# A change to a kernel

A Trainium2 kernel in raw Bass. Each change is traced through the code before it is run; then its result is given, and at the end why.

## The inputs

From the reference program:

~~~python
D_MODEL = 1024
BATCH = 1
SEQ = 128
DEPTH = 2
DEC_BATCH = 1
DEC_SEQ = 1024
PAST_LEN = 128
GRID_W = 64
CHUNK = 64
EPS = 1e-6
HEAD_DIM = 64
D_MIX = D_MODEL
HG_W = D_MIX // 4
SSD_W = D_MIX // 2
RET_W = D_MIX - HG_W - SSD_W
HG_HEADS = HG_W // HEAD_DIM
HG_DK = HEAD_DIM
HG_DV = HEAD_DIM
SSD_HEADS = SSD_W // HEAD_DIM
SSD_P = HEAD_DIM
SSD_N = 64
SSD_GROUPS = 2
SSD_CONV = 3
SSD_CONV_CH = SSD_W + 2 * SSD_GROUPS * SSD_N
RET_HEADS = RET_W // HEAD_DIM
RET_DK = HEAD_DIM
RET_DV = HEAD_DIM
RET_BWD_OFFSET = 0.5
ROPE_BASE = 10000.0
HG_COLS = 5 * HG_W
SSD_COLS = SSD_W + SSD_CONV_CH + 2 * SSD_HEADS
RET_COLS = 4 * RET_W
D_IN = HG_COLS + SSD_COLS + RET_COLS
N_EXPERTS = 16
EC_CAPACITY_FACTOR = 2
D_EXPERT = 512
kernel_name = "hybrid_diffusion_ctx_prefix_step"
_drawn_inputs = setup_inputs
def setup_inputs(seed: int = 0) -> dict:
    key = jax.random.key(seed)
    ks = iter(jax.random.split(key, 32))
    f32 = jnp.float32
    def nrm(shape, scale):
        return jax.random.normal(next(ks), shape, f32) * scale
    L, D = DEPTH, D_MODEL
    dt0 = jnp.exp(jax.random.uniform(next(ks), (L, 2, SSD_HEADS), f32, math.log(1e-3), math.log(1e-1)))
    a0 = jax.random.uniform(next(ks), (L, 2, SSD_HEADS), f32, 1.0, 16.0)
    return {
        "x_prompt": nrm((BATCH, SEQ, D), 1.0),
        "x_sample": nrm((DEC_BATCH, DEC_SEQ, D), 1.0),
        "state_hgrn": nrm((DEC_BATCH, L, 2, HG_HEADS, HG_DK, HG_DV), 0.5),
        "state_ssd": nrm((DEC_BATCH, L, 2, SSD_HEADS, SSD_N, SSD_P), 0.5),
        "state_ret": nrm((DEC_BATCH, L, 2, RET_HEADS, RET_DK, RET_DV), 0.5),
        "c": nrm((DEC_BATCH, D), 1.0),
        "c_ctx": nrm((D,), 1.0),
        "norm1_g": 1.0 + nrm((L, D), 0.02),
        "norm2_g": 1.0 + nrm((L, D), 0.02),
        "final_g": 1.0 + nrm((D,), 0.02),
        "w_ada": nrm((L, D, 6 * D), D ** -0.5),
        "b_ada": nrm((L, 6 * D), 0.02),
        "w_in": nrm((L, D, D_IN), D ** -0.5),
        "w_out": nrm((L, D_MIX, D), D_MIX ** -0.5),
        "hg_lb": nrm((L, 2, HG_W), 1.0),
        "hg_norm_g": 1.0 + nrm((L, HG_W), 0.02),
        "ssd_conv_w": nrm((L, SSD_CONV, SSD_CONV_CH), SSD_CONV ** -0.5),
        "ssd_conv_b": nrm((L, SSD_CONV_CH), 0.02),
        "ssd_dt_bias": dt0 + jnp.log(-jnp.expm1(-dt0)),
        "ssd_a_log": jnp.log(a0),
        "ssd_d": 1.0 + nrm((L, SSD_HEADS), 0.1),
        "ssd_norm_g": 1.0 + nrm((L, SSD_W), 0.02),
        "ret_norm_g": 1.0 + nrm((L, RET_W), 0.02),
        "w_router": nrm((L, D, N_EXPERTS), D ** -0.5),
        "w_gate": nrm((L, N_EXPERTS, D, D_EXPERT), D ** -0.5),
        "w_up": nrm((L, N_EXPERTS, D, D_EXPERT), D ** -0.5),
        "w_down": nrm((L, N_EXPERTS, D_EXPERT, D), D_EXPERT ** -0.5),
    }
def setup_inputs(seed=0):
    import zlib
    import numpy as np
    out = dict(_drawn_inputs(seed))
    spreads = {}
    factors = {'state_hgrn': 8.0,
     'state_ret': 2.705,
     'final_g': 7.878,
     'hg_norm_g': 13.807,
     'ssd_norm_g': 8.226,
     'ret_norm_g': 14.285,
     'norm2_g': 2.903}
    for name, (base, spread) in spreads.items():
        noise = np.random.default_rng([zlib.crc32(name.encode()), seed]).standard_normal(out[name].shape)
        drawn = base * np.exp(spread * noise) if base else spread * noise
        out[name] = jnp.asarray(drawn.astype(out[name].dtype))
    for name, factor in factors.items():
        out[name] = (out[name] * factor).astype(out[name].dtype)
    return out
~~~

## The kernel

This version passes the check below. Parts that the changes do not touch are left out, as marked.

~~~python
import math
from contextlib import ExitStack
import numpy as np
import concourse.bass as bass
from concourse import mybir
F32 = mybir.dt.float32
U8 = mybir.dt.uint8
U32 = mybir.dt.uint32
ALU = mybir.AluOpType
ACT = mybir.ActivationFunctionType
AX = mybir.AxisListType.X
P = 128
D = 1024
DC = D // P
# ... lines 15 to 18 left out
NT = T // P
# ... lines 20 to 24 left out
NE = 16
# ... lines 26 to 30 left out
A_EARLY = 2 * D
M_STEP = 2 * D // (NT - 1)
# ... lines 33 to 36 left out
C_ID, C_ONE = 0, 128
C_TRI = 256
# ... lines 39 to 45 stand in the diff
C_N = C_SIN + NT * 64
HB, RB, SB = (6, 0), (0, 2), (2, 4)
def shape_constants():
# ... lines 49 to 56 left out
    for lev in range(NL):
        half = P >> (lev + 1)
        mid = t // (2 * half) * 2 * half + half
        masks[:, lev] = (r // (2 * half) == t // (2 * half)) & ((r < mid) != (t < mid))
    for d in range(2):
        for h in range(4):
            lg = math.log1p(-(2.0 ** (-5.0 - 0.5 * d - h)))
            c[:, C_RM + h * P:C_RM + (h + 1) * P] += np.exp(lg * np.abs(t - r)) * ((r <= t) if d == 0 else (r >= t))
# ... lines 65 to 71 left out
    for tile in range(NT):
        tok = np.arange(P) + (tile - 1) * P
        ang = np.concatenate([(tok // GRID_W)[:, None] * inv, (tok % GRID_W)[:, None] * inv], 1)
        co, si = (np.cos(ang), np.sin(ang)) if tile else (np.ones_like(ang), np.zeros_like(ang))
# ... lines 76 to 82 stand in the diff
    def __init__(self, k, start=1):
        self.k, self.start = k, start
    def by(self, n, i=None):
        return n * self.k + ((i - self.k if i is not None else 0) + self.start)
    def before(self, n):
        return n * self.k + (1 - self.k)
def trunk(nc, x_prompt, x_sample, state_hgrn, state_ssd, state_ret, c, c_ctx, norm1_g, norm2_g, final_g,
# ... lines 90 to 93 left out
    with ctx:
# ... lines 95 to 104 left out
        cst = sb("cst", [P, C_N])
        lev_mask = sb("lev_mask", [P, NL, P], U8)
        ident = cst[:, C_ID:C_ID + P]
        ones = cst[:, C_ONE:C_ONE + P]
        tri = cst[:, C_TRI:C_TRI + 4 * P].rearrange("p (j t) -> p j t", j=4)
# ... lines 110 to 117 left out
        scale2 = sb("scale2", [P, NT, DC])
        shift2 = sb("shift2", [P, NT, DC])
        head_row = sb("head_row", [P, 40])
        w_r = sb("w_r", [P, DC, NE])
# ... lines 122 to 124 left out
        dtee = sb("dtee", [P, NT, 16])
        etot = sb("etot", [P, NT, 16])
# ... lines 127 to 133 stand in the diff
            def take(*shape):
                n = int(np.prod(shape))
                assert at[0] + n <= WORK, (at[0], n, WORK)
                v = work[:, at[0]:at[0] + n]
                at[0] += n
                if len(shape) > 1:
                    names = "abcd"[:len(shape)]
                    v = v.rearrange(f"p ({' '.join(names)}) -> p {' '.join(names)}", **dict(zip(names, shape)))
                return v
            return take
        bank = ctx.enter_context(nc.psum_tensor("bank", [P, 8, 512], F32))
        signals, sem = {}, {}
        def by(name, n, i=None):
            return signals[name].by(n, i)
        def before(name, n):
            return signals[name].before(n)
        W_BLOCKS = {"A": [(W_Q, 512)], "B": [(W_F, 512)], "G": [(W_G, 256), (W_DT, 16)], "U": [(W_X, 768)],
                    "V": [(W_RV, 512)], "Z": [(W_Z, 512)], "K": [(W_RQ, 512)]}
        p_w, W_SEM = {}, {}
        take = carve()
# ... lines 154 to 167 left out
        gate_row = work[:, WORK - 4 * D:WORK].rearrange("p (a b c) -> p a b c", a=2, b=2)
        take = carve(DC * (512 + 512 + 272))
# ... lines 170 to 175 left out
        take = carve(W_END + 10 * (NT + 1) * HD)
        a_slab0 = [take(DC, 512) for _ in range(4)]
        take = carve()
# ... lines 179 to 183 left out
        take = carve(W_END)
# ... lines 185 to 191 left out
        take = carve(W_END + 10 * (NT + 1) * HD)
# ... lines 193 to 198 left out
        take = carve(S_END)
# ... lines 200 to 208 left out
        take = carve(S_END)
# ... lines 210 to 233 left out
        take = carve()
# ... lines 235 to 237 left out
        take = carve(DC * (512 + 512 + 272))
# ... lines 239 to 244 left out
        take = carve(S_END)
# ... lines 246 to 249 left out
        r_x1 = take(D)
        r_xn = take(D)
# ... lines 252 to 257 stand in the diff
        LISTS = 96
        e_wg = [take(DC, DE) for _ in range(2)]
# ... lines 260 to 285 left out
        take = carve()
# ... lines 287 to 293 left out
        def arrive(eng):
            eng.drain().then_inc(phase_end, 1)
        def barrier(eng, l, ph):
            arrive(eng)
            meet(eng, l, ph)
        def meet(eng, l, ph):
            eng.wait_ge(phase_end, (l * NPH + ph) * 5)
            eng.sem_inc(tick, 1)
        class Link:
            def __init__(self, eng, name, n):
                self.eng, self.name, self.n, self.i = eng, name, n, 0
            def __call__(self, ins, last=False, steps=1):
                self.i += steps
                ins.then_inc(sem[self.name], steps)
                if last:
                    assert self.i == signals[self.name].k, (self.name, self.i)
                else:
                    self.eng.wait_ge(sem[self.name], by(self.name, self.n, self.i))
                return ins
            def hold(self, ins):
                self(ins)
# ... lines 315 to 321 stand in the diff
            "h_lv": 8, "h_lc": 8, "h_dS": 2, "h_oe": 2, "h_qe": 1, "h_st": 48,
            "z_in": 16, "u_mm": 1, "u_ev": 1, "z_mm": 3, "z_eZ": 1, "z_eK": 1, "z_eV": 1, "z_st": 32,
            "l_dt": 18, "l_bex": 1, "l_dec0": 1,
            "l_cv": 4, "l_silu": 1, "l_rope": 4, "l_rkb": 1, "l_v": 2, "l_wt": 3, "l_sum": 36, "l_row": 16, "l_ex": 3, "l_T": 2, "l_ev3": 1,
            "l_ev4": 2, "l_BC": 1, "l_ar": 1, "l_pe": 1, "l_at": 2, "l_oS": 1, "l_oeR": 1, "l_oeS": 1,
            "l_dS": 4, "l_incA": 1, "l_incD": 2, "l_qe": 1, "l_qc": 1, "l_st": 48,
# ... lines 328 to 334 stand in the diff
            "e_xta": 1, "e_gu": 4, "e_sg": 4, "e_h": 4, "e_dn": 3, "e_y": 3, "e_sc": 16, "e_scp": 64,
        }
# ... lines 337 to 352 left out
        def halves(v, level, second):
            half = P >> (level + 1)
            lead = " ".join("xyz"[:len(v.shape) - 2])
            w = v.rearrange(f"p {lead} (n two i) -> p {lead} n two i", two=2, i=half)
            return w[(slice(None),) * (len(v.shape) - 1) + (slice(None), int(second), slice(None))]
        def crossed(pair, half, part=slice(0, P), c=slice(0, 2 * P)):
            v = pair[part]
            return bass.AP(v.tensor, v.offset + c.start, [list(v.ap[0]), [2 * half, (c.stop - c.start) // (2 * half)], [2 * P + half, 2], [1, half]])
        def opposite(tot, first, half):
            m = 2 * P // half
            v = tot[:, first:, :]
            return bass.AP(v.tensor, v.offset + 1, [list(v.ap[0]), [2, m // 2], [m - 1, 2], [0, half]])
        def tile_rows(t):
            return bass.ds(t * P, P)
        MIX = (0,) + tuple(range(NT - 1, 0, -1))
# ... lines 368 to 380 left out
        def _(sp):
# ... lines 382 to 387 left out
            def load_w_in(l, tags):
                for tag in tags:
                    o = 0
                    for c0, w in W_BLOCKS[tag]:
                        sp.dma_start(p_w[tag][:, :, o:o + w], w_in[l].rearrange("(c p) n -> p c n", p=P)[:, :, c0:c0 + w]).then_inc(sem[W_SEM[tag]], 16)
# ... lines 393 to 423 left out
            def load_slab(l, t, m, i):
# ... lines 425 to 429 left out
                c0 = A_EARLY + (2 * t + i) * M_STEP
                sp.dma_start(p_slab, w_ada[l].rearrange("(p c) n -> p c n", c=DC)[:, :, c0:c0 + M_STEP]).then_inc(sem["m_in"], 16)
# ... lines 432 to 465 left out
            def load_res(l, t, n):
                sp.wait_ge(sem["r_x1"], before("r_x1", n))
                sp.sem_inc(tick, 1)
                sp.dma_start(r_x, residual_rows(l, t)).then_inc(sem["r_x_in"], 16)
            def store_sum(t, n):
                sp.wait_ge(sem["r_x1"], by("r_x1", n))
                sp.sem_inc(tick, 1)
                sp.dma_start(x_d[tile_rows(t), :], r_x1).then_inc(sem["r_xst"], 16)
            def store_normed(t, n):
                sp.wait_ge(sem["r_xn"], by("r_xn", n))
                sp.sem_inc(tick, 1)
                sp.dma_start(xn_d[tile_rows(t), :], r_xn).then_inc(sem["r_nst"], 16)
# ... lines 478 to 495 left out
            def load_vectors(l):
# ... lines 497 to 506 left out
                sp.dma_start(w_r[:, :, :], w_router[l].rearrange("(c p) e -> p c e", p=P)).then_inc(sem["a_rows_in"], 16)
# ... lines 508 to 514 left out
            sp.dma_start(cst[:, :], const_f).then_inc(const_in, 16)
# ... lines 516 to 530 left out
            for l in range(DEPTH):
# ... lines 532 to 571 left out
                barrier(sp, l, 2)
# ... lines 573 to 603 left out
                barrier(sp, l, 3)
# ... lines 605 to 611 left out
                for j in range(1, NT):
                    n = l * NT + j + 1
                    load_res(l, MIX[j], n)
                    store_sum(MIX[j - 1], n - 1)
                    if j + 3 < NT:
                        load_mix(l, j + 3)
# ... lines 618 to 627 stand in the diff
                    for i in range(4):
                        load_early(nl, i)
# ... lines 630 to 632 left out
                meet(sp, l, 5)
# ... lines 634 to 646 left out
                barrier(sp, l, 6)
# ... lines 648 to 658 left out
        def _(pe):
            def turn(out, in_, k=P):
                return pe.transpose(out, in_, cst[0:k, C_ID:C_ID + k])
            def condition_rows(i, m):
                pe.wait_ge(sem["m_in"], by("m_in", m, 16 + 16 * i))
                c0 = 256 * i
                for ch in range(DC):
                    g = ch % 4
                    mm = pe.matmul(bank[32 * g:32 * g + 32, 2, c0:c0 + M_STEP], cond_wide[:, ch, :], p_slab[:, ch, :], start=(ch < 4), stop=(ch >= 4))
# ... lines 668 to 690 left out
            def turn_rows(n):
                pe.wait_ge(sem["e_xg"], by("e_xg", n))
                for q in range(2):
                    for i in range(4):
                        mm = turn(bank[:, q, i * P:(i + 1) * P], e_x[:, (4 * q + i) * P:(4 * q + i + 1) * P])
                    mm.then_inc(sem["e_xT"], 1)
                for ch in range(DC):
                    mm = turn(bank[:, 2, ch * CAP_P:(ch + 1) * CAP_P], e_xp[0:CAP_P, ch * P:(ch + 1) * P], CAP_P)
# ... lines 699 to 712 left out
            def down(n, m, p):
                pe.wait_ge(sem[f"e_d{p}"], by(f"e_d{p}", m))
                def token_rows(bk, c0):
                    for f in range(FC):
                        pe.wait_ge(sem["e_h"], by("e_h", n, f + 1))
                        mm = pe.matmul(bank[:, bk, :], e_h[:, f, 0:CAP_S], e_wd[p][:, f, c0:c0 + 512], start=(f == 0), stop=(f == FC - 1))
                    mm.then_inc(sem["e_dn"], 1)
                token_rows(3, 0)
                for f in range(FC):
                    for g in range(4):
                        mm = pe.matmul(bank[32 * g:32 * g + CAP_P, 6, 0:Q], e_h[:, f, CAP_S:], e_wd[p][:, f, Q * g:Q * (g + 1)],
                                       start=(f == 0), stop=(f == FC - 1))
                mm.then_inc(sem["e_dn"], 1)
                token_rows(7, 512)
            def inter(l, j):
                t, n, m = MIX[j], l * NT + j + 1, l * (NT - 1) + j
                name, k = set_of(l, j)
                pe.wait_ge(sem[name], k)
                if t + 1 < NT:
                    pe.wait_ge(sem["s_b"], by("s_b", l + 1, 2 * (NT - 1 - t)))
                pe.wait_ge(sem["r_o"], before("r_o", n))
                q = r_qe2[j % 2]
                for b in range(4):
                    for h in range(2):
                        for d, st in ((0, st_f[:, t]), (1, st_b[:, t + 1])):
                            mm = pe.matmul(bank[:, 7 * h, b * HD:(b + 1) * HD], q[rows(h), d * 4 + b, :], st[rows(h), (HB[d] if b < 2 else RB[d] - 2) + b, :],
                                           start=(d == 0), stop=(d == 1))
                mm.then_inc(sem["r_i1"], 1)
                for d, st in ((0, st_f[:, t]), (1, st_b[:, t + 1])):
                    for g in range(2):
                        mm = pe.matmul(bank[:, 1 + g, d * 256:(d + 1) * 256], q[rows(g), 8, :], st[rows(g), SB[d]:SB[d] + 4, :], start=True, stop=True)
                mm.then_inc(sem["r_i2"], 1)
            def turn_y(n):
                pe.wait_ge(sem["r_y"], by("r_y", n))
                pe.wait_ge(sem["r_yt"], before("r_yt", n))
                for half in range(2):
                    for i in range(4):
                        ch = half * 4 + i
                        mm = turn(bank[:, 3 + half, i * P:(i + 1) * P], r_y[:, ch * P:(ch + 1) * P])
                    mm.then_inc(sem["r_yT"], 1)
            def project(n, half):
                pe.wait_ge(sem["r_yt"], by("r_yt", n))
                pe.wait_ge(sem["r_gy"], before("r_gy", n))
# ... lines 756 to 773 stand in the diff
            def early_columns(l):
                _, slabs, er = early_buffers(l)
                def columns(i):
                    pe.wait_ge(sem["a_er"], by("a_er", l + 1, i + 1))
                    for b in range(4):
                        mm = pe.matmul(bank[:, 7, 8 * i + 2 * b:][:, 0:2], er[:, i, b * P:(b + 1) * P], cst[:, C_PICK:C_PICK + 2], start=True, stop=True)
# ... lines 780 to 792 left out
            for l in range(DEPTH):
# ... lines 794 to 797 left out
                barrier(pe, l, 1)
# ... lines 799 to 809 left out
                for t in range(NT):
# ... lines 811 to 837 left out
                    def grams(i):
                        bk, half = 4 if i % 2 == 0 else 6, 1 << (i - 1) if i else 0
# ... lines 840 to 904 left out
                barrier(pe, l, 2)
# ... lines 906 to 917 left out
                pe.matmul(bank[:, 4, 0:144], ones, la_all[:, :, :], start=True, stop=True).then_inc(sem["l_sum"], 1)
# ... lines 919 to 922 left out
                turn(bank[0:NT * 16 - P, 5, P:2 * P], sums[:, P:NT * 16]).then_inc(sem["l_sum"], 1)
# ... lines 924 to 928 left out
                for t in range(NT):
# ... lines 930 to 963 left out
                    for i in range(4):
                        for half in range(2):
                            mm = pe.matmul(bank[rows(half), 2, i * HD:(i + 1) * HD], l_rkb[:, i * P + half * HD:][:, :HD], l_rv[:, (i % 2) * P + half * HD:][:, :HD],
# ... lines 967 to 988 left out
                barrier(pe, l, 3)
                pe.wait_ge(sem["r_w_in"], by("r_w_in", nl))
                project(l * NT + 1, 0)
                inter(l, 1)
                project(l * NT + 1, 1)
                for i in range(4):
                    pe.wait_ge(sem["a_diag"], by("a_diag", nl, i + 1))
                    if i >= 2:
                        pe.wait_ge(sem["a_rowcp"], by("a_rowcp", nl, i - 1))
                    elif i == 1:
                        pe.wait_ge(sem["r_o"], by("r_o", l * NT + 2, 2))
                    for half in range(2):
                        mm = pe.matmul(bank[:, (3, 1)[i % 2] + half, :], ones, s_diag[i][:, 4 * half:4 * half + 4, :], start=True, stop=True)
                    mm.then_inc(sem["a_rowmm"], 1)
                pe.wait_ge(sem["a_rowcp"], by("a_rowcp", nl))
                inter(l, 2)
                for j in range(1, NT):
# ... lines 1006 to 1023 stand in the diff
                    mm = turn(bank[0:LISTS, 1, i * P:(i + 1) * P], k_lg[:, i, :])
                mm.then_inc(sem["k_aT"], 1)
# ... lines 1026 to 1029 left out
                for i in range(2):
                    mm = turn(bank[:, 0, i * LISTS:(i + 1) * LISTS], k_t[:, i, :], LISTS)
                mm.then_inc(sem["k_T"], 1)
                barrier(pe, l, 5)
# ... lines 1034 to 1045 left out
                barrier(pe, l, 6)
        @block.scalar
        def _(act):
            def ev(out, in_, func=ACT.Copy, **kw):
                return act.activation(out, in_, func, **kw)
# ... lines 1051 to 1059 left out
            def early(l):
# ... lines 1061 to 1067 left out
                ev(small[:, 40:56], head_row[:, 16:32], ACT.Exp).then_inc(act_once, 1)
            def square_x(n):
# ... lines 1070 to 1072 left out
                ev(p_xn, p_x, ACT.Square, accum_out=small[:, 0:1]).then_inc(sem["p_ss"], 1)
# ... lines 1074 to 1097 left out
            def tile_h(t, n, m):
# ... lines 1099 to 1112 left out
                def pack_keys(i):
                    half = 1 << (i - 1)
# ... lines 1115 to 1118 left out
                    ev(v, crossed(h_K, half)).then_inc(sem["h_kc"], 1)
# ... lines 1120 to 1196 left out
            def modulate_a(n):
                act.wait_ge(sem["e_xT"], by("e_xT", n, 2))
                act.wait_ge(sem["e_gu"], before("e_gu", n))
                for ch in range(4, DC):
                    last = ev(e_xt[:, ch, 0:CAP_S], bank[:, 1, (ch - 4) * P:(ch - 3) * P], ACT.Identity,
                              scale=scale2[:, 1, ch:ch + 1], bias=shift2[:, 1, ch:ch + 1])
# ... lines 1203 to 1208 left out
            def squares_o(l, j):
                n = l * NT + j + 1
                act.wait_ge(sem["r_o"], by("r_o", n))
                act.wait_ge(sem["r_red"], before("r_red", n))
                ev(r_sq, r_o2[j % 2], ACT.Square).then_inc(sem["r_sq"], 1)
            def take_yT(n):
                for half in range(2):
# ... lines 1216 to 1221 stand in the diff
                ev(r_junk, r_x1, ACT.Square, accum_out=small[:, 0:1]).then_inc(sem["r_ss"], 1)
            for l in range(DEPTH):
# ... lines 1224 to 1226 left out
                barrier(act, l, 1)
# ... lines 1228 to 1234 left out
                for tag in "UV":
                    c0, w = W_BLOCKS[tag][0][0], sum(w for _, w in W_BLOCKS[tag])
                    act.dma_start(p_w[tag], w_in[l].rearrange("(c p) n -> p c n", p=P)[:, :, c0:c0 + w]).then_inc(sem[W_SEM[tag]], 16)
# ... lines 1238 to 1240 left out
                barrier(act, l, 2)
# ... lines 1242 to 1263 left out
                barrier(act, l, 3)
# ... lines 1265 to 1267 left out
                for i in range(4):
                    act.wait_ge(sem["a_rowmm"], by("a_rowmm", nl, i + 1))
                    b0 = (3, 1)[i % 2]
                    ev(gate_row[:, i // 2, i % 2, :], bank[:, b0:b0 + 2, :].rearrange("p a b -> p (a b)")).then_inc(sem["a_rowcp"], 1)
                squares_o(l, 2)
                for j in range(1, NT):
# ... lines 1274 to 1282 stand in the diff
                act.wait_ge(sem["k_aT"], by("k_aT", nl))
                ev(aff_two[0], bank[0:LISTS, 1, :]).then_inc(sem["k_at"], 1)
                if nl < DEPTH:
                    early(nl)
                barrier(act, l, 5)
# ... lines 1288 to 1293 left out
                barrier(act, l, 6)
            for t in range(NT):
# ... lines 1296 to 1301 left out
                ev(f_junk, f_x[:, t], ACT.Square, accum_out=small[:, t:t + 1]).then_inc(sem["p_ss"], 1)
        @block.vector
        def _(dve):
            def tt(out, a, b, op=ALU.mult):
                return dve.tensor_tensor(out, a, b, op)
            def bc(v, n):
                return v.unsqueeze(len(v.shape)).broadcast_to(list(v.shape) + [n])
# ... lines 1309 to 1332 left out
            def early(l):
                dve.wait_ge(sem["a_used"], by("a_used", l + 1))
                dve.wait_ge(sem["a_vecs"], by("a_vecs", l + 1, 1))
                tt(mod[:, 0:16, :], bank[:, 7, 0:32].rearrange("p (a b) -> p a b", b=2), bc(vecs[:, 16:32], 2), ALU.add).then_inc(sem["a_vecs"], 1)
                dve.wait_ge(sem["a_vecs"], by("a_vecs", l + 1))
                spread(0, 0, scale1, shift1)
            def norm_x(n):
                dve.wait_ge(sem["p_rstd"], by("p_rstd", n))
                dve.wait_ge(sem["p_xT"], before("p_xT", n))
                dve.tensor_scalar(p_xn, p_x, small[:, 2:3], None, ALU.mult).then_inc(sem["p_xn"], 1)
# ... lines 1343 to 1367 left out
            def tile_h(t, n, m):
# ... lines 1369 to 1386 left out
                for i in range(8):
# ... lines 1388 to 1390 left out
                    if i:
                        half = 1 << (i - 1)
                        if i == 1:
                            dve.wait_ge(sem["h_kc"], by("h_kc", n, 1))
                        for pair, first in ((h_K, 1), (h_Q, 0)):
                            v = crossed(pair, half)
                            tt(v, v, opposite(h_tot[i - 1], first, half)).then_inc(sem["h_x"], 1)
# ... lines 1398 to 1437 left out
            def exponents(t, n):
# ... lines 1439 to 1441 left out
                tt(l_ex, l_row[:, 0], bc(l_sum[:, t, 0:8], P), ALU.subtract).then_inc(sem["l_ex"], 1)
                tt(l_row[:, 1], l_row[:, 1], bc(l_sum[:, t, 8:16], P), ALU.subtract).then_inc(sem["l_ex"], 1)
# ... lines 1444 to 1491 left out
            def modulate_d(n):
# ... lines 1493 to 1501 left out
                tt(e_xt[:, :, CAP_S:], e_xt[:, :, CAP_S:], bc(shift2[:, 0, :], CAP_P), ALU.add).then_inc(sem["e_xtd"], 1)
# ... lines 1503 to 1507 left out
            def weighted(e, n):
# ... lines 1509 to 1515 left out
                dve.scalar_tensor_tensor(out=e_y[:, 0:512], in0=bank[:, 3, :], scalar=e_g[:, 0:1],
                                         in1=gate_row[:, 1, 1, 0:512], op0=ALU.mult, op1=ALU.mult).then_inc(sem["e_y"], 1)
                dve.wait_ge(sem["e_dn"], by("e_dn", n, 2))
                dve.scalar_tensor_tensor(out=e_yp[:, 0:Q], in0=bank[:, 6, 0:Q], scalar=e_g[:, 1:2],
                                         in1=e_gq, op0=ALU.mult, op1=ALU.mult).then_inc(sem["e_y"], 1)
                dve.wait_ge(sem["e_dn"], by("e_dn", n))
                dve.scalar_tensor_tensor(out=e_y[:, 512:D], in0=bank[:, 7, :], scalar=e_g[:, 0:1],
                                         in1=gate_row[:, 1, 1, 512:D], op0=ALU.mult, op1=ALU.mult).then_inc(sem["e_y"], 1)
# ... lines 1524 to 1531 left out
            def diagonal(i, nl):
                k0 = 16 if i < 2 else 40
                tt(s_diag[i], ident.unsqueeze(1).broadcast_to([P, DC, P]), bc(mod[:, k0:k0 + 8, i % 2], P)).then_inc(sem["a_diag"], 1)
            def mix_states(l, j):
                t, n, m = MIX[j], l * NT + j + 1, l * (NT - 1) + j
                r_o = r_o2[j % 2]
# ... lines 1538 to 1549 left out
                o_s = r_o[:, 256:768]
                ln(tt(o_s, o_s, r_t1, ALU.add))
                ln(tt(o_s, o_s, r_t2, ALU.add))
            def mix_gate(l, j):
                n, r_o = l * NT + j + 1, r_o2[j % 2]
                name, k = set_of(l, j)
                dve.wait_ge(sem[name], k)
                ln = Link(dve, "r_o", n)
                ln.i = 4 if j else 0
                o_s, o_r = r_o[:, 256:768], r_o[:, 768:1024].rearrange("p (a b) -> p a b", b=HD)
                ln(tt(o_s, o_s, r_g2[j % 2][:, 0:512]), steps=1 if j else 5)
                ln(dve.tensor_reduce(small[:, 4:8], o_r, AX, ALU.add))
                ln(dve.tensor_scalar(small[:, 4:8], small[:, 4:8], -1.0 / HD, None, ALU.mult))
                ln(tt(o_r, o_r, bc(small[:, 4:8], HD), ALU.add), last=True)
            def sums(n):
                dve.wait_ge(sem["r_sq"], by("r_sq", n))
                dve.wait_ge(sem["r_var"], before("r_var", n))
                dve.tensor_reduce(small[:, 32:48], r_sq.rearrange("p (a b) -> p a b", b=HD), AX, ALU.add).then_inc(sem["r_red"], 1)
                dve.wait_ge(sem["r_red"], by("r_red", n, 1))
                dve.tensor_reduce(small[:, 8:9], small[:, 36:44], AX, ALU.add).then_inc(sem["r_red"], 1)
            def normed(l, j):
                n, r_o = l * NT + j + 1, r_o2[j % 2]
# ... lines 1572 to 1574 left out
                tt(v, r_o.rearrange("p (a b) -> p a b", b=HD), bc(small[:, 48:64], HD)).then_inc(sem["r_y"], 1)
# ... lines 1576 to 1578 left out
            def gated(kind, n):
                dve.wait_ge(sem["r_x1"], before("r_x1", n))
                for half in range(2):
                    dve.wait_ge(sem["r_out"], by("r_out", n, half + 1))
                    tt(r_gy[:, half * 512:(half + 1) * 512], bank[:, 5 + half, :],
                       gate_row[:, 0, kind, half * 512:(half + 1) * 512]).then_inc(sem["r_gy"], 1)
                dve.wait_ge(sem["r_gy"], by("r_gy", n))
                dve.wait_ge(sem["r_x_in"], by("r_x_in", n))
                dve.wait_ge(sem["r_xst"], before("r_xst", n))
                dve.wait_ge(sem["r_ss"], before("r_ss", n))
# ... lines 1589 to 1608 stand in the diff
                    early(0)
                barrier(dve, l, 1)
# ... lines 1611 to 1621 left out
                barrier(dve, l, 2)
# ... lines 1623 to 1625 left out
                ln = Link(dve, "l_dt", nl)
                ln(tt(dt_all[:, :, :], dt_all[:, :, :], bias, ALU.add))
                ln(dve.scalar_tensor_tensor(out=flat[1], in0=dts, scalar=-1.0, in1=dts, op0=ALU.mult, op1=ALU.min))
# ... lines 1629 to 1634 left out
                ln(dve.tensor_scalar(flat[2], flat[3], 1.0 / 17, None, ALU.mult))
                for odd in (15, 13, 11, 9, 7, 5, 3):
                    ln(dve.scalar_tensor_tensor(out=flat[2], in0=flat[2], scalar=1.0 / odd, in1=flat[3], op0=ALU.add, op1=ALU.mult))
                ln(dve.scalar_tensor_tensor(out=flat[2], in0=flat[2], scalar=1.0, in1=flat[0], op0=ALU.add, op1=ALU.mult))
                ln(dve.tensor_scalar(dts, dts, 0.0, None, ALU.max))
                ln(dve.scalar_tensor_tensor(out=dts, in0=flat[2], scalar=2.0, in1=dts, op0=ALU.mult, op1=ALU.add))
                ln(dve.scalar_tensor_tensor(out=la_all[:, :, :], in0=dt_all[:, :, :], scalar=-1.0,
                                            in1=small[:, 40:56].unsqueeze(1).broadcast_to([P, NT, 16]), op0=ALU.mult, op1=ALU.mult), last=True)
# ... lines 1643 to 1645 left out
                for d in range(2):
                    for g in range(2):
                        dve.tensor_copy(dec[rows(g), :, d, SB[d]:SB[d] + 4], etot[rows(g), :, 8 * d + 4 * g:8 * d + 4 * g + 4])
                    last = dve.tensor_copy(dec[:, :, d, RB[d]:RB[d] + 2], cst[:, C_RT + 2 * d:C_RT + 2 * d + 2].unsqueeze(1).broadcast_to([P, NT, 2]))
# ... lines 1650 to 1654 left out
                barrier(dve, l, 3)
                for i in range(4):
                    diagonal(i, nl)
                spread(24, 8, scale2, shift2)
# ... lines 1659 to 1662 left out
                dve.wait_ge(sem["a_rowmm"], by("a_rowmm", nl, 1))
                dve.wait_ge(sem["a_rowcp"], by("a_rowcp", nl, 1))
                gated(0, l * NT + 1)
# ... lines 1666 to 1690 stand in the diff
                ln(dve.memset(k_lg, -1.0))
                ln(dve.tensor_reduce(k_red, lg_all[:, :, :], AX, ALU.max))
                ln(tt(lg_all[:, :, :], lg_all[:, :, :], bc(k_red, NE), ALU.subtract), last=True)
                dve.wait_ge(sem["k_e"], by("k_e", nl))
                ln = Link(dve, "k_soft", nl)
                ln(dve.tensor_reduce(k_red, lg_all[:, :, :], AX, ALU.add))
                ln(dve.reciprocal(k_red, k_red))
                ln(tt(k_lg.rearrange("p i (s x) -> p s i x", s=3)[:, 0:2, :, 0:NE], lg_all[:, 1:NT, :].rearrange("p (s i) x -> p s i x", s=2),
                      bc(k_red[:, 1:NT].rearrange("p (s i) -> p s i", s=2), NE)))
                ln(tt(k_lg[:, 0, 64:64 + NE], lg_all[:, 0, :], k_red[:, 0:1].broadcast_to([P, NE])), last=True)
                dve.wait_ge(sem["k_at"], by("k_at", nl))
                dve.sem_inc(tick, 1)
                ln = Link(dve, "k_r", nl)
# ... lines 1704 to 1742 left out
                barrier(dve, l, 5)
# ... lines 1744 to 1751 left out
                barrier(dve, l, 6)
# ... lines 1753 to 1760 left out
        def _(pool):
            def tt(out, a, b, op=ALU.mult):
                return pool.tensor_tensor(out, a, b, op)
            def bc(v, n):
                return v.unsqueeze(len(v.shape)).broadcast_to(list(v.shape) + [n])
# ... lines 1766 to 1773 left out
            def rstd(src, mid, out, ss, rv, rs, used, n):
# ... lines 1775 to 1777 left out
                pool.tensor_scalar(small[:, mid:mid + 1], small[:, src:src + 1], 1.0 / D, EPS, ALU.mult, ALU.add).then_inc(sem[rv], 1)
# ... lines 1779 to 1781 left out
                tt(small[:, out:out + 1], small[:, mid:mid + 1], minus_half[:, 0:1], ALU.pow).then_inc(sem[rs], 1)
# ... lines 1783 to 1790 left out
            def step_back(l, t):
# ... lines 1792 to 1795 left out
                tt(r_step, st_b[:, t + 2], bc(dec[:, t + 1, 1, :], HD)).then_inc(sem["s_b"], 1)
# ... lines 1797 to 1799 left out
            def step_on(l, t):
# ... lines 1801 to 1810 left out
                tt(temp, st_f[:, t], bc(dec[:, t, 0, :], HD)).then_inc(sem["s_f"], 1)
# ... lines 1812 to 1814 left out
            def variances(n):
# ... lines 1816 to 1824 left out
                tt(small[:, 48:64], small[:, 32:48], minus_half[:, :], ALU.pow).then_inc(sem["r_rs"], 1)
            def residual(n):
                rstd(0, 1, 2, "r_ss", "r_rv2", "r_rs2", "r_xn", n)
            for l in range(DEPTH):
                nl = l + 1
                barrier(pool, l, 1)
                with pool.Fori(0, NT) as t:
                    rstd(0, 1, 2, "p_ss", "p_rv", "p_rstd", "p_xn", l * NT + t + 1)
                barrier(pool, l, 2)
# ... lines 1834 to 1870 left out
                def weighted_values(t, n):
# ... lines 1872 to 1886 left out
                    tt(l_sk.rearrange("p (a b) -> p a b", b=HD), xs, bc(head_row[:, 32:40], HD)).then_inc(sem["l_v"], 1)
# ... lines 1888 to 1908 left out
                barrier(pool, l, 3)
# ... lines 1910 to 1925 left out
                barrier(pool, l, 4)
                for g in range(4):
                    pool.tensor_copy(e_gq[32 * g:32 * g + 32, :], gate_row[32 * g:32 * g + 32, 1, 0, Q * g:Q * (g + 1)])
                arrive(pool)
# ... lines 1930 to 1941 left out
                def scatter(e, n):
# ... lines 1943 to 1960 left out
                    pool.indirect_dma_start(x_d, bass.IndirectOffsetOnAxis(ap=k_j[:, 0:1].bitcast(U32), axis=0), e_y, None, compute_op=ALU.add)\
                        .then_inc(sem["e_sc"], 16)
# ... lines 1963 to 1968 stand in the diff
                pool.wait_ge(sem["e_xg"], by("e_xg", l * NE + 1))
                pool.sem_inc(tick, 1)
# ... lines 1971 to 1981 left out
                meet(pool, l, 6)
            for g in range(NT // 3):
                n = DEPTH * NT + g + 1
                ss, rv, rs = (small[:, o + 3 * g:o + 3 * g + 3] for o in (0, 16, 32))
                pool.wait_ge(sem["p_ss"], by("p_ss", DEPTH * NT + 3 * g + 3))
                pool.sem_inc(tick, 1)
                pool.tensor_scalar(rv, ss, 1.0 / D, EPS, ALU.mult, ALU.add).then_inc(sem["p_rv"], 1)
# ... lines 1989 to 2012 left out
~~~

## The check

Each version is built for the chip and then run in the instruction-level simulator with its race detector on. The run must end, and the outputs must be finite and agree with the reference within bounds. A version can fail by a data race, a semaphore race, a deadlock, NaN or inf, wrong values, a read of memory that it has not written, or a refusal by the build. The simulator fills memory that was never written with NaN and refuses most reads of bytes that still belong to an earlier tile. The race detector takes semaphore waits and drains, with what follows from them, as order. Queue order serves between TensorE's matmuls and transposes, except in the row-tile case below; on another engine it does not order a compute instruction's write after an earlier compute instruction's read, whatever the distance. It also counts as data races, when nothing orders them, two engines on one PSUM bank and 32-partition quadrant, reads included; two matmuls from different row tiles of one tiling mode into one bank and quadrant; and two Pool instructions in which different Q7 cores both read or both write the same 16 partitions, the cores being counted from each operand's start partition. A wait on an engine's compute instruction covers its earlier compute instructions. Most reads of SBUF or PSUM bytes last written under another tensor's name are refused, padding included.

## Change 1, to the kernel above

~~~diff
--- before.py
+++ after.py
@@ -39,7 +39,7 @@
 C_RK = C_TRI + 4 * P
 C_RT = C_RK + 8
 C_PICK = C_RT + 4
-C_RM = C_PICK + 2
+C_RM = C_PICK + NE
 C_RQ = C_RM + 4 * P
 C_COS = C_RQ + 4 * P
 C_SIN = C_COS + NT * 64
@@ -76,7 +76,7 @@
         for j, sc in enumerate((1.0, HD ** -0.5)):
             c[:, C_COS + tile * 64 + j * 32:][:, :32] = co * sc
             c[:, C_SIN + tile * 64 + j * 32:][:, :32] = si * sc
-    for j in range(2):
+    for j in range(NE):
         c[:, C_PICK + j] = i % 32 == j
     return c.astype(np.float32), masks.reshape(P, NL * P)
 class Signal:
@@ -127,7 +127,7 @@
         dec = sb("dec", [P, NT, 2, 8])
         small = sb("small", [P, 64])
         lg_all = sb("lg_all", [P, NT, NE])
-        WORK = 48024
+        WORK = 48008
         work = sb("work", [P, WORK])
         def carve(start=0):
             at = [start]
@@ -252,6 +252,11 @@
         r_ht = take(DC, P)
         r_junk = take(D)
         r_step = take(8, HD)
+        r_wr = take(2, DC, 32)
+        r_wb = take(2, DC, NE)
+        r_bt = take(2, NE)
+        r_bias = take(2, NE)
+        r_l4 = take(P)
         s_diag = [v.rearrange("p (a b) -> p a b", b=P) for v in (r_gy, r_xn, r_junk)] + [r_ht]
         Q = D // 4
         take = carve(DC * (512 + 512 + 272))
@@ -315,7 +320,7 @@
                 self.eng.sem_inc(tick, 1)
         COUNTS = {
             "a_rows_in": 144, "gain_in": 48, "a_slab0_in": 16, "a_slab1_in": 16, "a_slab2_in": 16, "a_slab3_in": 16, "a_used": 5, "a_er": 4, "m_in": 32, "m_used": 2, "m_row": 2, "a_vecT": 1, "a_vecs": 2,
-            "a_diag": 4, "a_rowmm": 4, "a_rowcp": 4,
+            "a_diag": 9, "a_rowmm": 5, "a_rowcp": 4,
             "p_x_in": 16, "p_ss": 1, "p_rv": 1, "p_rstd": 1, "p_xn": 1, "p_xT": 1, "p_hTd": 1, "p_hTa": 1, "p_hst": 16,
             "p_mm": 3, "p_eA": 1, "p_q": 1, "p_eB": 1, "p_f": 3, "p_sg": 1, "p_eG": 1, "p_gst": 16,
             "h_T": 3, "h_ev1": 3 , "h_qk": 2, "h_tt": 8, "h_x": 14, "h_kc": 7, "h_kb": 2,
@@ -328,7 +333,7 @@
             "s_in": 128, "s_f": 14, "s_b": 14, "s_out": 128, "r_w_in": 16,
             "r_in0": 48, "r_in1": 48, "r_x_in": 16, "r_gg": 1, "r_i1": 1, "r_i2": 1, "r_o": 8, "r_sq": 1,
             "r_red": 2, "r_var": 1, "r_rs": 1, "r_y": 2, "r_yT": 2, "r_yt": 2, "r_out": 2, "r_gy": 2, "r_x1": 1,
-            "r_ss": 1, "r_rv2": 1, "r_rs2": 1, "r_xn": 1, "r_xT": 2, "r_ht": 1, "r_lg": 1, "r_lgc": 1,
+            "r_ss": 1, "r_rv2": 1, "r_rs2": 1, "r_xn": 1, "r_xT": 2, "r_htd": 1, "r_hta": 2, "r_lg": 2, "r_lgc": 1,
             "r_xst": 16, "r_nst": 16,
             "k_mx": 3, "k_e": 1, "k_soft": 4, "k_aT": 1, "k_at": 1, "k_r": 3 * (CAP_S // 8) + 5, "k_done": 2, "k_T": 1,
             "e_w0": 32, "e_w1": 32, "e_d0": 16, "e_d1": 16, "e_ic": 1, "e_jc": 1, "e_gc": 1, "e_xg": 32, "e_xT": 3, "e_xtd": 2,
@@ -618,10 +623,11 @@
                     store_normed(MIX[j - 1], n - 1)
                 store_sum(MIX[NT - 1], l * NT + NT)
                 store_normed(MIX[NT - 1], l * NT + NT)
+                arrive(sp)
                 for name, k in (("r_xst", l * NT + NT), ("r_nst", l * NT + NT), ("s_out", nl)):
                     sp.wait_ge(sem[name], by(name, k))
                     sp.sem_inc(tick, 1)
-                barrier(sp, l, 4)
+                meet(sp, l, 4)
                 arrive(sp)
                 if nl < DEPTH:
                     load_vectors(nl)
@@ -756,18 +762,24 @@
                 for ch in range(DC):
                     mm = pe.matmul(bank[:, 5 + half, :], r_yt[:, ch, :], r_w[:, ch, half * 512:(half + 1) * 512], start=(ch == 0), stop=(ch == DC - 1))
                 mm.then_inc(sem["r_out"], 1)
-            def turn_xn(n):
-                pe.wait_ge(sem["r_xn"], by("r_xn", n))
+            def turn_sum(n):
+                pe.wait_ge(sem["r_x1"], by("r_x1", n))
+                pe.wait_ge(sem["r_lgc"], before("r_lgc", n))
                 for half in range(2):
                     for i in range(4):
                         ch = half * 4 + i
-                        mm = turn(bank[:, 7 * half, i * P:(i + 1) * P], r_xn[:, ch * P:(ch + 1) * P])
+                        mm = turn(bank[:, 7 * half, i * P:(i + 1) * P], r_x1[:, ch * P:(ch + 1) * P])
                     mm.then_inc(sem["r_xT"], 1)
-            def router(n):
-                pe.wait_ge(sem["r_ht"], by("r_ht", n))
+            def router(n, cd):
+                pe.wait_ge(sem["r_htd"], by("r_htd", n))
+                pe.wait_ge(sem["r_hta"], by("r_hta", n, 1))
                 for ch in range(DC):
-                    mm = pe.matmul(bank[:, 1, 0:NE], r_ht[:, ch, :], w_r[:, ch, :], start=(ch == 0), stop=(ch == DC - 1))
+                    g = ch % 4
+                    mm = pe.matmul(bank[32 * g:32 * g + 32, 0, 2 * P:3 * P], r_wr[:, cd, ch, :], r_ht[:, ch, :], start=(ch < 4), stop=(ch >= 4))
                 mm.then_inc(sem["r_lg"], 1)
+            def pick(n):
+                pe.wait_ge(sem["r_hta"], by("r_hta", n))
+                pe.matmul(bank[:, 7, 2 * P:2 * P + NE], r_l4, cst[:, C_PICK:C_PICK + NE], start=True, stop=True).then_inc(sem["r_lg"], 1)
             def early_vectors(l):
                 pe.wait_ge(sem["a_rows_in"], by("a_rows_in", l + 1))
                 turn(bank[:, 6, 0:88], early_buffers(l)[0][0:88, :], 88).then_inc(sem["a_vecT"], 1)
@@ -1006,18 +1018,23 @@
                     n = l * NT + j + 1
                     turn_y(n)
                     if j + 2 < NT:
-                        if j >= 2:
-                            pe.wait_ge(sem["r_lgc"], by("r_lgc", n - 2))
                         inter(l, j + 2)
+                    if j >= 2:
+                        pick(n - 2)
                     project(n, 0)
-                    turn_xn(n - 1)
+                    if j == 1:
+                        pe.wait_ge(sem["a_diag"], by("a_diag", nl, 8))
+                        pe.matmul(bank[:, 7, 2 * P:2 * P + 2 * NE], ones, r_bt, start=True, stop=True).then_inc(sem["a_rowmm"], 1)
+                        pe.wait_ge(sem["a_diag"], by("a_diag", nl))
+                    if j + 2 < NT:
+                        pe.wait_ge(sem["r_o"], by("r_o", n + 2, 2))
+                    turn_sum(n - 1)
                     project(n, 1)
-                    if j >= 2:
-                        pe.wait_ge(sem["r_lgc"], by("r_lgc", n - 2))
-                    router(n - 1)
-                turn_xn(l * NT + NT)
-                pe.wait_ge(sem["r_lgc"], by("r_lgc", l * NT + NT - 1))
-                router(l * NT + NT)
+                    router(n - 1, int(j > 1))
+                pick(l * NT + NT - 1)
+                turn_sum(l * NT + NT)
+                router(l * NT + NT, 1)
+                pick(l * NT + NT)
                 barrier(pe, l, 4)
                 pe.wait_ge(sem["k_soft"], by("k_soft", nl))
                 for i in range(4):
@@ -1216,6 +1233,13 @@
                     act.wait_ge(sem["r_yT"], by("r_yT", n, half + 1))
                     act.wait_ge(sem["r_out"], before("r_out", n))
                     ev(r_yt[:, 4 * half:4 * half + 4, :], bank[:, 3 + half, :].rearrange("p (a b) -> p a b", a=4)).then_inc(sem["r_yt"], 1)
+            def take_sum(n):
+                act.wait_ge(sem["r_xT"], by("r_xT", n, 2))
+                act.wait_ge(sem["r_lg"], before("r_lg", n) - 1)
+                ev(r_ht[:, 4:8, :], bank[:, 7, :].rearrange("p (a b) -> p a b", a=4)).then_inc(sem["r_hta"], 1)
+            def take_logits(n):
+                act.wait_ge(sem["r_lg"], by("r_lg", n, 1))
+                ev(r_l4, bank[:, 0, 2 * P:3 * P]).then_inc(sem["r_hta"], 1)
             def squares_x(n):
                 act.wait_ge(sem["r_x1"], by("r_x1", n))
                 act.wait_ge(sem["r_rv2"], before("r_rv2", n))
@@ -1274,9 +1298,13 @@
                     n = l * NT + j + 1
                     take_yT(n)
                     squares_x(n - 1)
+                    take_sum(n - 1)
                     if j + 2 < NT:
                         squares_o(l, j + 2)
+                    take_logits(n - 1)
                 squares_x(l * NT + NT)
+                take_sum(l * NT + NT)
+                take_logits(l * NT + NT)
                 barrier(act, l, 4)
                 act.wait_ge(sem["k_mx"], by("k_mx", nl))
                 ev(lg_all[:, :, :], lg_all[:, :, :], ACT.Exp).then_inc(sem["k_e"], 1)
@@ -1589,20 +1617,27 @@
                 tt(r_x1, r_x, r_gy, ALU.add).then_inc(sem["r_x1"], 1)
             def second_norm(n):
                 dve.wait_ge(sem["r_rs2"], by("r_rs2", n))
-                dve.wait_ge(sem["r_xT"], before("r_xT", n))
                 dve.wait_ge(sem["r_nst"], before("r_nst", n))
                 dve.tensor_scalar(r_xn, r_x1, small[:, 2:3], None, ALU.mult).then_inc(sem["r_xn"], 1)
-            def modulated(t, n):
-                for ch in range(DC):
-                    if ch % 4 == 0:
-                        dve.wait_ge(sem["r_xT"], by("r_xT", n, ch // 4 + 1))
-                        dve.wait_ge(sem["r_lg"], before("r_lg", n))
-                    last = dve.tensor_scalar(r_ht[:, ch, :], bank[:, 7 * (ch // 4), (ch % 4) * P:(ch % 4 + 1) * P],
-                                             scale2[:, t, ch:ch + 1], shift2[:, t, ch:ch + 1], ALU.mult, ALU.add)
-                last.then_inc(sem["r_ht"], 1)
+            def take_sum(n):
+                dve.wait_ge(sem["r_xT"], by("r_xT", n, 1))
+                dve.wait_ge(sem["r_lg"], before("r_lg", n) - 1)
+                dve.tensor_copy(r_ht[:, 0:4, :], bank[:, 0, :].rearrange("p (a b) -> p a b", a=4)).then_inc(sem["r_htd"], 1)
             def logits(t, n):
                 dve.wait_ge(sem["r_lg"], by("r_lg", n))
-                dve.tensor_copy(lg_all[:, t, :], bank[:, 1, 0:NE]).then_inc(sem["r_lgc"], 1)
+                dve.wait_ge(sem["r_rs2"], by("r_rs2", n))
+                dve.scalar_tensor_tensor(out=lg_all[:, t, :], in0=bank[:, 7, 2 * P:2 * P + NE], scalar=small[:, 2:3], in1=r_bias[:, int(t > 0), :],
+                                         op0=ALU.mult, op1=ALU.add).then_inc(sem["r_lgc"], 1)
+            def router_weights(nl):
+                ln = Link(dve, "a_diag", nl)
+                ln.i = 4
+                ln(dve.memset(r_wr, 0.0))
+                for cd in range(2):
+                    tt(r_wb[:, cd], w_r[:, :, :], bc(shift2[:, cd, :], NE))
+                    last = tt(r_wr[:, cd, :, 0:NE], w_r[:, :, :], bc(scale2[:, cd, :], NE))
+                ln(last)
+                for cd in range(2):
+                    ln(dve.tensor_reduce(r_bt[:, cd, :], r_wb[:, cd].rearrange("p c e -> p e c"), AX, ALU.add))
             for l in range(DEPTH):
                 nl = l + 1
                 if l == 0:
@@ -1666,25 +1701,30 @@
                 mix_states(l, 2)
                 mix_gate(l, 2)
                 sums(l * NT + 3)
+                router_weights(nl)
                 dve.wait_ge(sem["a_rowcp"], by("a_rowcp", nl))
                 for j in range(1, NT):
                     n = l * NT + j + 1
                     if j >= 2:
+                        logits(MIX[j - 2], n - 2)
                         gated(1, n - 1)
                     if j + 1 < NT:
                         normed(l, j + 1)
                     if j + 2 < NT:
                         mix_states(l, j + 2)
+                    if j == 1:
+                        dve.wait_ge(sem["a_rowmm"], by("a_rowmm", nl))
+                        dve.tensor_copy(r_bias, bank[:, 7, 2 * P:2 * P + 2 * NE].rearrange("p (a b) -> p a b", a=2)).then_inc(sem["a_diag"], 1)
                     second_norm(n - 1)
                     if j + 2 < NT:
                         mix_gate(l, j + 2)
-                    modulated(MIX[j - 1], n - 1)
+                    take_sum(n - 1)
                     if j + 2 < NT:
                         sums(n + 2)
-                    logits(MIX[j - 1], n - 1)
+                logits(MIX[NT - 2], l * NT + NT - 1)
                 gated(1, l * NT + NT)
+                take_sum(l * NT + NT)
                 second_norm(l * NT + NT)
-                modulated(MIX[NT - 1], l * NT + NT)
                 logits(MIX[NT - 1], l * NT + NT)
                 barrier(dve, l, 4)
                 ln = Link(dve, "k_mx", nl)
@@ -1963,6 +2003,8 @@
                     quarter(2)
                     quarter(3)
                 pool.wait_ge(sem["k_r"], by("k_r", nl))
+                for name in ("r_xst", "r_nst"):
+                    pool.wait_ge(sem[name], by(name, l * NT + NT))
                 pool.sem_inc(tick, 1)
                 gather(0, l * NE + 1)
                 meet(pool, l, 5)
~~~

### Trace

1. The diff, hunk by hunk.
- `C_PICK` grows from 2 to 16 columns. `WORK` falls from 48024 to 48008.
- New carves: `r_wr`, `r_wb`, `r_bt`, `r_bias`, `r_l4`.
- Counts: `a_diag` 9, `a_rowmm` 5, `r_htd` 1, `r_hta` 2, `r_lg` 2. `r_ht` is removed.
- SP arrives at phase 4 before it waits on `r_xst`, `r_nst`, `s_out`.
- PE: `turn_sum` reads `r_x1` into banks 0 and 7. `router` writes bank 0, columns 256:384, by quadrant. `pick` writes bank 7, columns 256:272. The loop is reordered and gets a bias matmul into bank 7.
- ACT: `take_sum` and `take_logits` are new.
- DVE: `second_norm` loses its `r_xT` wait. `take_sum` and `router_weights` are new, `logits` is rewritten, and the loop is reordered.
- Pool waits on `r_xst` and `r_nst` before `gather`.

2. Sizes. NT = 9. `by(n)` gives n·k+1−k+k relative to start: `by(n)` = nk+1, `by(n,i)` = (n−1)k+i+1, `before(n)` = (n−1)k+1 = `by(n-1)`. `cst` grows by 14 words and `work` shrinks by 16, so SBUF shrinks by 8 bytes. The new carves add 512+256+32+32+128 = 960 words. The carve start `S_END` is left out, so the assert and any overlap with `gate_row` cannot be summed.

3. Do the counts of `a_diag` and `a_rowmm` agree with the increments? DVE gives 4 from `diagonal`, 1 from the memset, 1 from `last`, 2 from the reduces and 1 from the `r_bias` copy, which makes 9. PE waits for step 8 (`r_bt` written) and then for step 9. `a_rowmm` has 4 plus the bias matmul, 5 in all. The printed old waits on both use indices 1 to 4, which keep their meaning. In `router_weights` each `ln` waits, so the memset precedes the `r_wr` writes and `r_wb` is complete before the reduces.

4. Is the bias matmul legal and clear of other bank 7 users? `matmul(bank[:, 7, 256:288], ones, r_bt)` has a moving operand of shape [128, 2, 16], 32 columns, passed like `ones` without a slice. At j = 1 it follows `inter(l, 3)`, which writes bank 7 for h = 1, and `project(n, 0)`. Its only own wait is `a_diag` step 8. DVE reaches step 8 in `router_weights`, before the loop. DVE reads the output of `inter(l, 3)` in `mix_states(l, 3)` inside trip j = 1. The PSUM reads of `mix_states` are in lines left out. PE's new wait `r_o, by(n + 2, 2)` before `turn_sum` marks step 2 of `r_o` as the release of banks 0 and 7, and it stands after the bias matmul.

5. Does a wait before the bias matmul cover `mix_states(l, 3)`? For l = 0, j = 1, n = 2:
- `turn_y(2)` waits on `r_y` 2, from `normed(l, 1)`, before the loop.
- `inter(l, 3)` waits on `r_o` `before(4)` = tile 3, from `mix_gate(l, 2)`, before the loop.
- `project(2, 0)` waits on `r_yt` 2 and on `r_gy` `before(2)`, from `gated(0, 1)`, before the loop.

None reaches `mix_states(l, 3)`. In the other direction, DVE waits on `a_rowmm` `by(nl)` only after `mix_states(l, j + 2)`. The PE write to bank 7 columns 256:288 and the DVE read of bank 7 columns 0:256 are therefore unordered, on all four quadrants. The Trainium skill, PSUM — Partial Sum Buffer, states that different addresses in one bank and quadrant still collide. This is a race, given that `mix_states` reads what `inter` put in bank 7; that line is left out, though `inter` writes the bank for that tile and no printed ACT function of this phase takes it.

6. Does `pick(n - 2)` have the same exposure? At j = 2, n = 3, PE runs `inter(l, 4)` and then `pick(1)`, which waits only on `r_hta` `by(1)`. DVE's trip begins with `logits(MIX[0], 1)`, which waits on `r_lg` `by(1)` = 3, the increment of `pick(1)`. `mix_states(l, 4)` comes later on DVE, so its bank 7 read follows the pick. The `logits` read of bank 7 follows `inter(l, 4)` through PE order, and the next PE write to bank 7 is `turn_sum(2)`, held by `r_lgc` `before(2)`. This pair is ordered. The bias copy has no such place at the head of trip 1.

7. Is `r_x1` released by PE before it is rewritten? `turn_sum(n - 1)` reads it. `gated(1, n)` rewrites it in DVE's next trip, after `logits(n - 1)` has waited on `r_lg` `by(n-1)`. `pick(n - 1)` comes after `turn_sum(n - 1)` on PE, and a wait covers earlier instructions. The final `gated(1, 9)` follows `logits(8)` in the same way.

8. Banks 0 and 7 around `inter`. `inter(l, j + 2)` writes both banks.
- Bank 0 was last read by ACT `take_logits(n - 2)`, issued in ACT's trip j−1. Take j = 2, n = 3: `take_logits(1)` waits on `router(1)` at the end of PE trip 1. PE trip 2 then runs `turn_y(3)`, waiting on `r_yt` `before(3)` = `take_yT(2)`, which stands before `take_logits(1)` on ACT.
- `inter(l, 4)` waits on the set load, on `s_b`, and on `r_o` tile 4 from `mix_gate(l, 3)`. None of these follows `take_logits(1)`.
- `r_y` 3 comes from `normed(l, 2)` in DVE trip 1, also earlier.
- The wait on `r_hta` `by(1)` sits in `pick(1)`, after `inter`. The removed `r_lgc` wait stood before `inter`, and nothing replaces it there.

So `inter(l, 4)` writes `bank[:, 0, 0:256]` unordered against ACT's read of `bank[:, 0, 256:384]`. Both accesses are printed, and `set_of` is left out but names the 48-count loads `r_in0`/`r_in1`. This is a second bank conflict, on every trip j = 2 to 6.

9. `router` itself. It waits on `r_htd` (DVE's bank 0 read and half of `r_ht`) and on `r_hta` step 1. Four column quadrants each take ch = g with start and ch = g+4 without. Groups in different quadrants of a bank are independent, and K = 128 is a single row tile. The stationary operand `r_wr[:, cd, ch, :]` is [128, 32], written in full by the memset. `pick` sums rows with `i % 32 == j`, which adds the four partial sums.

10. `small[:, 2:3]`. `logits(n - 2)` reads it in trip j. Pool rewrites it for tile n−1 only after `r_ss` n−1, which follows `gated(1, n - 1)`, later on DVE, whose increment covers `logits`. The value read is that of tile n−2.

11. Is there a cycle? DVE `take_sum(1)` needs `r_xT` step 1. `turn_sum(1)` needs `r_o` tile 4 step 2 and `a_diag` 9, both earlier on DVE. For n = 1, `before("r_lg", 1) - 1` = 0 passes. At the tail `take_sum(9)` needs `turn_sum(9)`, which needs `r_lgc` 8 and `r_x1` 9, both issued before it. No printed wait blocks for ever.

12. SP's early arrival. `x_d` and `xn_d` stores are now awaited by Pool before `gather`. The last `r_x1` and `r_xn` stores may still be reading while phase 4 buffers are written; those carves are left out, so that overlap is not settled.

13. Weighing. Steps 5 and 8 find bank accesses by two engines that no wait orders on any schedule. The bias matmul against `mix_states(l, 3)` in layer 0 comes first, resting on a read that is left out. `inter(l, 4)` against `take_logits(1)` on bank 0 rests on printed lines. A refusal for space stays possible but cannot be summed. The forecast is a data race on PSUM.

Verdict before the run: it fails with a data race (chance of passing: 7 in 100).

### Result

The version failed with a data race.

~~~text
PsumBankConflict: PSUM bank conflict (core 0): DVE READ(bank) and the earlier PE WRITE(bank) both use PSUM bank 7, partitions 0-31, and nothing orders them: the earlier instruction is PE instruction #2134 and engine DVE is only synchronized with PE instructions through #2121.
Prior Instruction I-4199 :  PE Matmult wait:S[a_diag]>=9 out=[dt.float32@bank_set+3840:[[4096, 128], [1, 32]]] in=[dt.float32@work_set+39296:[[48008, 128], [1, 32]], dt.float32@cst_set+128:[[2972, 128], [1, 128]]] start_tensor_calc=True stop_tensor_calc=True tile_size=(128, 128) tile_position=(0, 0)  update:S[a_rowmm]++1
Current Instruction I-12845 : DVE TensorTensor out=[dt.float32@work_set+11456:[[48008, 128], [768, 2], [128, 2], [1, 64]]] in=[dt.float32@work_set+11456:[[48008, 128], [768, 2], [128, 2], [1, 64]], dt.float32@bank_set+3584:[[4096, 128], [1, 256]]] op=AluOpType.add  update:S[r_o]++1
~~~

## Trying a fix

Step 5 found it: I-4199, writing `bank_set+3840`, is the bias matmul, and I-12845, reading 256 columns from `bank_set+3584` with `r_o` as its update, is the `mix_states(l, 3)` read. The bias matmul must follow `r_o` step 2. Step 8's conflict on bank 0 is mended too.

~~~diff
--- before.py
+++ after.py
@@ -1019,14 +1019,16 @@
                     turn_y(n)
                     if j + 2 < NT:
+                        if j >= 2:
+                            pe.wait_ge(sem["r_hta"], by("r_hta", n - 2))
                         inter(l, j + 2)
                     if j >= 2:
                         pick(n - 2)
                     project(n, 0)
+                    if j + 2 < NT:
+                        pe.wait_ge(sem["r_o"], by("r_o", n + 2, 2))
                     if j == 1:
                         pe.wait_ge(sem["a_diag"], by("a_diag", nl, 8))
                         pe.matmul(bank[:, 7, 2 * P:2 * P + 2 * NE], ones, r_bt, start=True, stop=True).then_inc(sem["a_rowmm"], 1)
                         pe.wait_ge(sem["a_diag"], by("a_diag", nl))
-                    if j + 2 < NT:
-                        pe.wait_ge(sem["r_o"], by("r_o", n + 2, 2))
                     turn_sum(n - 1)
                     project(n, 1)
~~~

The bias matmul now waits for `r_o` step 2, and DVE asks for it only after `mix_states(l, 3)`, so no cycle forms. `inter` now waits until `take_logits(n - 2)` has read bank 0; that read needs only PE trip j - 1. No count or space changes. The remaining risks are SP's early arrival, whose buffer overlaps rest on left-out carves, and expert choices shifted by the router's new rounding. A pass is likely. Chance of passing: 77 in 100.

The patched version passed the check.

The run confirms the two edits together; neither was run alone, and the patched version was not run on a chip. It cures the fault, giving up the overlap of `inter(l, j + 2)` with `take_logits(n - 2)`. "must follow" is too strong: a free bank would do. "needs only PE trip j - 1" is false: ACT first runs `squares_o(l, j + 1)`, which waits on DVE's `mix_gate(l, j + 1)`.

## Why change 1 failed

Two engines on one PSUM bank and quadrant need an order even on disjoint columns. The Trainium skill, PSUM — Partial Sum Buffer, says so; on a chip, accesses that overlap in time raise a hardware error, and the colliding reads mostly return wrong data. Before the change no bias matmul existed, the router's output was in bank 1, and PE waited for `r_lgc` of tile n - 2 before `inter(l, j + 2)`.

The trace in hindsight. Step 5 decided it and holds. It rested on the left-out PSUM read in `mix_states`; the message confirms a DVE read of bank 7, columns 0:256, that increments `r_o`. The two `o_s` adds are steps 3 and 4 and write 512 columns each, where I-12845 writes 256, so the read is done by step 2, which agrees with step 4's inference about the release wait.

The failing run got past the build, which settles the assert doubted in step 2; the assert does not test an overlap with `gate_row`. The patched version leaves the carves and SP's early arrival as they were and passed, so neither step 2's overlap nor step 12's showed in the check.

Step 8's bank 0 conflict was never reported, because the check stopped earlier and the patch added its wait in the same run. Both accesses are printed, but the claim that no wait of `inter(l, 4)` follows `take_logits(1)` also rests on left-out lines: what Pool waits for before it raises `s_b`, and what SP waits for before the set loads. Step 13 is too strong in resting it on printed lines alone.

To carry over. When a change puts a new matmul output into unused columns of a PSUM bank that another engine still reads, find the wait that releases the bank and check that it stands before the new matmul in PE's queue, or that the reader waits for the new matmul before it reads, as DVE does for `pick` in step 6. Disjoint columns give no separation within one bank and quadrant.
